# A change to a kernel

A Trainium2 kernel in raw Bass. Each change is traced through the code before it is run; then its result is given, and at the end why.

## The inputs

From the reference program:

~~~python
D_MODEL = 1024
BATCH = 1
SEQ = 256
DEPTH = 2
N_MIXERS = 3
RET_HEADS = 4
RET_QK_DIM = D_MODEL // RET_HEADS
RET_V_DIM = 2 * D_MODEL // RET_HEADS
RET_CHUNK = 256
S5_WIDTH = D_MODEL
S5_GROUP = 16
S5_GROUPS = S5_WIDTH // S5_GROUP
S5_STATE = 64
S5_CHUNK = 1024
S5_DT_MIN = 1e-3
S5_DT_MAX = 1e-1
MOBA_HEADS = 8
MOBA_HEAD_DIM = D_MODEL // MOBA_HEADS
MOBA_BLOCK = 256
MOBA_TOPK = 3
MOBA_Q_CHUNK = 32
D_FF = 3584
N_EXPERTS = 8
TOP_K = 2
MOE_BLOCK = 256
NORM_EPS = 1e-6
NEG_INF = -1e30
kernel_name = 'hybrid_retention_s5_moba_moe_trunk'
~~~

The reference program's inputs, by name, type and shape:

~~~text
x: float32 [1, 256, 1024]
norm_mix: float32 [2, 1024]
norm_ffn: float32 [2, 1024]
norm_final: float32 [1024]
ret_w_in: float32 [1, 1024, 6144]
ret_gn: float32 [1, 2048]
ret_w_out: float32 [1, 2048, 1024]
s5_w_in: float32 [1, 1024, 1024]
s5_a_re: float32 [1, 64, 64]
s5_a_im: float32 [1, 64, 64]
s5_log_step: float32 [1, 64]
s5_b_re: float32 [1, 64, 64, 16]
s5_b_im: float32 [1, 64, 64, 16]
s5_c_re: float32 [1, 64, 16, 64]
s5_c_im: float32 [1, 64, 16, 64]
s5_d: float32 [1, 1024]
s5_w_out: float32 [1, 1024, 2048]
moba_w_in: float32 [0, 1024, 3072]
moba_w_out: float32 [0, 1024, 1024]
ffn_w_gate: float32 [1, 1024, 3584]
ffn_w_up: float32 [1, 1024, 3584]
ffn_w_down: float32 [1, 3584, 1024]
moe_router: float32 [1, 1024, 8]
moe_w_gate: float32 [1, 8, 1024, 3584]
moe_w_up: float32 [1, 8, 1024, 3584]
moe_w_down: float32 [1, 8, 3584, 1024]
~~~

## The kernel

This version passes the check below. Parts that the changes do not touch are left out, as marked.

~~~python
import math
from contextlib import ExitStack
import numpy as np
import concourse.bass as bass
from concourse import mybir
F32 = mybir.dt.float32
F32R = mybir.dt.float32r
I32 = mybir.dt.int32
ALU = mybir.AluOpType
ACT = mybir.ActivationFunctionType
AX_X = mybir.AxisListType.X
P = 128
D = 1024
SEQ = 256
TT = SEQ // P
KT = D // P
EPS = 1e-6
HEADS = 4
# ... lines 19 to 22 left out
STEP = 4
KEPT = SEQ // STEP
QUARTERS = 4
QPAIRS = PAIRS // QUARTERS
QKT = KT // QUARTERS
FF = 3584
FC = 512
STEPS = FF // FC
FT = FC // P
# ... lines 32 to 43 left out
U_BANK = (0, 4, 4, 4)
TERMS = 2 * QKT * KEPT
MOE_U0 = S5_U0 + S5_IN_UNITS + S5_OUT_UNITS
# ... lines 47 to 51 left out
C_IDENT = 0
C_EVEN = C_IDENT + P
C_ODD = C_EVEN + 1
C_EPS = C_ODD + 1
# ... lines 56 to 62 left out
C_ONES = C_TRI + P
# ... lines 64 to 77 left out
def constants():
    c = np.zeros((P, C_COLS), np.float32)
    key = np.arange(P)[:, None].astype(np.float64)
    query = np.arange(SEQ)[None, :].astype(np.float64)
# ... lines 82 to 115 left out
def trunk(nc, A, consts, out):
    with ExitStack() as ctx:
        def sem(name):
            return ctx.enter_context(nc.semaphore(name))
# ... lines 120 to 127 left out
        H_OFF = SMALL + 5120
        resid = place("residual", [TT, D], F32, H_OFF)
        hn = place("normed_rows", [TT, D], F32, H_OFF + 8192)
# ... lines 131 to 138 left out
        W_OFF = K_OFF + 28672
# ... lines 140 to 142 left out
        act_rows = place("act_rows", [TT, FC], F32, W_OFF + 20480)
        qk_t = place("q_and_k_transposed", [2, 2, SEQ], F32, W_OFF + 24576)
# ... lines 145 to 203 left out
        ssq = small("sum_of_squares", [TT])
# ... lines 205 to 207 left out
        rstd = small("rstd", [TT])
        rstd_sq = small("rstd_squared", [TT])
        rstd_row = small("rstd_of_columns", [SEQ])
        rstd_diag = [place(f"rstd_diagonal{i}", [TT, P], F32, offset) for i, offset in enumerate((W_OFF + 24576, 12288))]
        bn_s = small("bn_stats", [TT, 6])
        bn_a = small("bn_mean_var", [TT, 2])
        hstd = small("head_std", [TT])
        hrstd = small("head_rstd", [TT])
# ... lines 216 to 249 left out
        PS = ctx.enter_context(nc.psum_tensor("PS", [P, 8, 512], F32))
        ident = cst[:, C_IDENT:C_IDENT + P]
        iota = cst[:, C_IOTA:C_IOTA + P]
        tri = cst[:, C_TRI:C_TRI + P]
        ones = cst[:, C_ONES:C_ONES + P]
        eps = cst[:, C_EPS:C_EPS + 1]
# ... lines 256 to 269 left out
        used = sem("units_used")
        x_landed = [sem(f"x_landed{t}") for t in range(TT)]
        c_landed = sem("first_constants_landed")
        c2_landed = sem("constants_landed")
# ... lines 274 to 280 left out
        moe_landed = sem("moe_params_landed")
        fin_landed = sem("final_gain_landed")
        resid_ready = sem("residual_ready")
# ... lines 284 to 289 stand in the diff
        diag_ready = sem("rstd_diagonal_ready")
        row_done = sem("rstd_row_done")
        glu0_done = sem("glu_last_unit_tile0_done")
        ssq0_done = sem("ssq0_done")
        ssq1_done = sem("ssq1_done")
# ... lines 295 to 300 left out
        xlo_ready = sem("x_lo_ready")
        qk_copied = sem("q_k_copied")
# ... lines 303 to 308 left out
        hstd_done = sem("head_std_done")
        y_normed = sem("y_normed")
        yt_done = sem("y_transposed_done")
        yt_hi = sem("y_transposed_hi")
        yt_lo = sem("y_transposed_lo")
# ... lines 314 to 347 left out
        st_re_ready = sem("states_re_ready")
        st_im_ready = sem("states_im_ready")
# ... lines 350 to 442 left out
        def _(sp):
            for t in range(TT):
                sp.dma_start(resid[:, t, :], A["x"][0, t * P:(t + 1) * P, :]).then_inc(x_landed[t], 16)
# ... lines 446 to 449 left out
            def load(n, kt, src, e=None):
                if is_spare(n, e):
                    signal = spare_landed[n - SPARE_U0]
                    if n == SPARE_U0:
                        sp.wait_ge(resid_ready, 3)
                        sp.wait_ge(used, MOE_U0)
                else:
                    signal = landed[ring_number(n, e) % RAW]
                    if n >= RAW:
                        last = n - RAW
                        if is_first(e):
                            r = ring_number(n, e) - RAW
                            if is_lent(r):
                                if n == S5_OUT_U0 + RAW - LENT:
                                    sp.wait_ge(bt_done, 2 * QUARTERS)
                                    sp.wait_ge(direct_done, QUARTERS)
                                else:
                                    sp.wait_ge(sy_done, QUARTERS)
# ... lines 468 to 473 left out
            for n, (kt, src) in enumerate(static_sources()):
                load(n, kt, src)
                if n == 3:
                    sp.dma_start(cst[:, C_FIRST:C_LOADED], consts[:, C_FIRST:C_LOADED]).then_inc(c2_landed, 16)
# ... lines 478 to 515 left out
            for ready, t in ((out0_ready, 0), (out1_ready, 1)):
                sp.wait_ge(ready, 1)
                sp.dma_start(out[0, t * P:(t + 1) * P, :], hn[:, t, :]).then_inc(stored, 16)
            sp.wait_ge(stored, 16 * TT)
        @block.gpsimd
        def _(pool):
            n_self = [0]
            def link(ins):
                n_self[0] += 1
                ins.then_inc(pool_self, 1)
                pool.wait_ge(pool_self, n_self[0])
            def tt(o, a, b, op):
                link(nc.gpsimd.tensor_tensor(o, a, b, op))
# ... lines 529 to 610 left out
            for i in range(STEP):
                w = [f.unsqueeze(2).to_broadcast([P, PAIRS, GROUP_W]) for f in (wr, wi)]
                if i == STEP - 1:
                    pool.wait_ge(decayed, HEADS)
# ... lines 615 to 632 left out
            pool.wait_ge(used, FFN_U0 + 1)
# ... lines 634 to 664 left out
            pool.wait_ge(used, S5_U0)
            for i in range(2):
                nc.gpsimd.memset(ct[i][:, :, :, :, :], 0.0).then_inc(ct_zero, 1)
            for qt in range(QUARTERS):
                if qt + 1 < QUARTERS:
                    pad_b(qt + 1)
                if qt < QUARTERS - 1:
# ... lines 672 to 676 left out
                    nc.gpsimd.tensor_tensor(x_im, x_im, turned[:, :], ALU.add).then_inc(st_im_ready, 1)
                    pool.wait_ge(st_im_ready, qt + 1)
            pool.wait_ge(last_im_ready, 1)
# ... lines 680 to 705 left out
            for t in range(TT):
                for j in range(2):
                    pool.indirect_dma_start(to_slots, bass.IndirectOffsetOnAxis(ap=pair_i[:, 0, j, t:t + 1], axis=0),
                                            hn[:, t, :], None).then_inc(rows_sent, 16)
# ... lines 710 to 737 left out
        def _(act):
            n_self = [0]
            def link(ins):
                n_self[0] += 1
                ins.then_inc(act_self, 1)
                act.wait_ge(act_self, n_self[0])
            def copy(o, i):
                return nc.scalar.activation(o, i, ACT.Copy)
# ... lines 746 to 748 left out
            def split_hi(n, e=None):
# ... lines 750 to 754 left out
                if n >= SPLIT:
                    act.wait_ge(used, count(n - SPLIT + 1, e, FFN_UNITS))
                copy(w_hi[:, n % SPLIT, :], raw_unit(n, e)).then_inc(hi_ready, 1)
            def norm_rows():
# ... lines 759 to 762 left out
                nc.scalar.activation(hn[:, 0, :], resid[:, 0, :], ACT.Square, accum_out=ssq[:, 0:1]).then_inc(ssq0_done, 1)
                act.wait_ge(ssq0_done, 1)
                act.wait_ge(ssq1_done, 1)
                act.wait_ge(x_landed[1], 16)
                nc.scalar.activation(std[:, :], ssq[:, :], ACT.Sqrt, scale=1.0 / D, bias=eps).then_inc(std_done, 1)
            def norm_later(i):
                load_sqrt()
                act.wait_ge(sum0_ready, i)
                nc.scalar.activation(hn[:, 0, :], resid[:, 0, :], ACT.Square, accum_out=ssq[:, 0:1]).then_inc(ssq0_done, 1)
                norm_split(i)
                act.wait_ge(resid_ready, i)
                nc.scalar.activation(hn[:, 1, :], resid[:, 1, :], ACT.Square, accum_out=ssq[:, 1:2]).then_inc(ssq1_done, 1)
                act.wait_ge(ssq0_done, i + 1)
                act.wait_ge(ssq1_done, i + 1)
                nc.scalar.activation(std[:, :], ssq[:, :], ACT.Sqrt, scale=1.0 / D, bias=eps).then_inc(std_done, 1)
            def norm_split(i, banks=range(KT // 2)):
                gain = (gains[:, 0:KT], gains[:, 2 * KT:3 * KT], gains[:, KT:2 * KT])[i]
                act.wait_ge(gains_ready, 1)
                for bank in banks:
                    act.wait_ge(xt_done, KT // 2 * i + bank + 1)
                    for j in range(2):
                        kt = 2 * bank + j
                        ins = nc.scalar.activation(xt_hi[:, kt, :], PS[:, bank, j * SEQ:(j + 1) * SEQ], ACT.Copy,
                                                   scale=gain[:, kt:kt + 1])
                    ins.then_inc(xhi_ready, 1)
            def dense():
                for i in range(FFN_UNITS):
                    for s in range(STEPS):
                        f0 = ffn_first(s)
                        if i in (6, 7) and s == 0:
                            act.wait_ge(c_turned, 1)
                            for g in range(2):
                                h = slice(STATES * g, STATES * (g + 1))
                                for j in (i - 6,):
                                    turned_c = PS[h, 4 + 2 * j:6 + 2 * j, :].rearrange("p a (m g n) -> p (a m) g n", g=2, n=GROUP_W)
                                    nc.scalar.activation(c_pow[h, 0, j, :, :], turned_c[:, :, g, :], ACT.Copy,
                                                         scale=1.0 - 2 * j).then_inc(c_copied, 1)
# ... lines 800 to 802 left out
                        if i == f0 + 7:
                            act.wait_ge(mult_done, s + 1)
                            if s > 1:
                                act.wait_ge(used, FFN_U0 + ffn_first(s - 1) + 6)
                            copy(by_f_tile(ht_hi[s % 2]), act_cols).then_inc(act_hi, 1)
                    if i >= AHEAD:
                        split_hi(FFN_U0 + i)
            def ffn(u0, s0, tts, e=None, each=None):
                silu_at = {ffn_first(s) + 4: s for s in range(STEPS)}
                evac_at = {7 if s == 0 else 41 if s == STEPS - 1 else 6 * s + 6: s for s in range(STEPS)}
                for i in range(FFN_UNITS):
                    if i in silu_at:
                        s = s0 + silu_at[i]
                        act.wait_ge(used, count(u0 + ffn_first(silu_at[i]) + 2, e, FFN_UNITS))
# ... lines 817 to 831 left out
            copy(gains[:, :], PS[:, 7, 0:7 * KT]).then_inc(gains_ready, 1)
            norm_split(0, range(2))
            act.wait_ge(landed[0], 16)
            copy(w_hi[:, 0, 0:UNIT // 2], raw[:, 0, 0:UNIT // 2]).then_inc(first_hi_half, 1)
            copy(w_hi[:, 0, UNIT // 2:UNIT], raw[:, 0, UNIT // 2:UNIT]).then_inc(hi_ready, 1)
# ... lines 837 to 841 left out
            def evac_yt(h):
                act.wait_ge(yt_done, h + 1)
                for ft in range(FT):
# ... lines 845 to 855 stand in the diff
                    ins = nc.scalar.activation(gated[:, t, :], PS[:, t, :], ACT.Silu, scale=rstd[:, t:t + 1])
                ins.then_inc(g_silu, 1)
            for h in range(HEADS):
                f0 = ret_first(h)
                last = RET_UNITS if h == HEADS - 1 else ret_first(h + 1)
                for n in range(f0, last):
                    if n == 3:
                        act.wait_ge(ar_done, 1)
                        nc.scalar.activation(par_in[q, 0, :], p1[q, :], ACT.Exp).then_inc(mag_done, 1)
                        act.wait_ge(angle_done, 1)
                        nc.scalar.activation(par_in[q, 1, :], p2[q, :], ACT.Sin, scale=0.5).then_inc(sin_done, 1)
# ... lines 867 to 878 stand in the diff
                            act.wait_ge(y_normed, h - 1)
                        gate_silu()
                    if h == 1 and n == f0 + 2:
                        act.wait_ge(par_t, 1)
                        copy(par[:, :, :], PS[:, 4, 0:5 * PAIRS].rearrange("p (a m) -> p a m", a=5)).then_inc(par_ready, 1)
                    if h == HEADS - 1 and n == f0 + 8:
                        act.wait_ge(used, f0 + 6)
                        act.wait_ge(y_normed, h)
# ... lines 887 to 893 stand in the diff
            for i in range(2):
                split_hi(FFN_U0 + i)
# ... lines 896 to 903 left out
            def copy_b(q, a):
# ... lines 905 to 910 left out
                copy(to, rows).then_inc(bt_copied, 1)
# ... lines 912 to 921 left out
            def copy_direct(q):
# ... lines 923 to 927 left out
                copy(to, rows).then_inc(direct_ready, 1)
            def magnitudes(q):
# ... lines 930 to 934 left out
                copy(mag_t[q % 2][:, :, 1:KEPT], mag4[:, c].unsqueeze(2).to_broadcast([P, QPAIRS, KEPT - 1])).then_inc(mag_ready, 1)
                copy(mag_t[q % 2][:, :, 0:1], cst[:, C_ZERO:C_ZERO + 1].unsqueeze(1).to_broadcast([P, QPAIRS, 1])).then_inc(mag_ready, 1)
# ... lines 937 to 940 left out
            def gelu_hi(q):
                act.wait_ge(gelu_done, q + 1)
                act.wait_ge(used, S5_OUT_U0)
                k = slice(2 * q, 2 * q + 2)
                copy(xt_hi[:, k, :], u_t[:, k, :]).then_inc(xhi_ready, 1)
# ... lines 946 to 977 left out
            for n in range(7, S5_IN_UNITS + S5_OUT_UNITS):
                if n == 10:
                    act.wait_ge(used, S5_U0 + 7)
                    nc.scalar.activation(glu_gate[:, :, :], PS[:, 0:2, :], ACT.Sigmoid).then_inc(glu_sig, 1)
                split_hi(S5_U0 + n)
            split_hi(MOE_U0)
            act.wait_ge(used, S5_U0 + 11)
            act.wait_ge(glu_read, 1)
            nc.scalar.activation(glu_gate[:, :, :], PS[:, 4:6, :], ACT.Sigmoid).then_inc(glu_sig, 1)
            split_hi(MOE_U0 + 1)
            load_sqrt()
            act.wait_ge(resid0_ready, 1)
# ... lines 990 to 997 stand in the diff
            act.wait_ge(hnt_done, 2)
            copy(hn_t[:, 1, 0:KT // 2, :], PS[:, 2, :].rearrange("p (b c) -> p b c", c=P)).then_inc(hnt_copied[1], 1)
            act.wait_ge(top_done, 1)
            for t in range(TT):
                nc.scalar.activation(r_exp[:, t, :], logit[:, t, :], ACT.Exp, bias=neg_top[:, t:t + 1]).then_inc(exp_done, 1)
            for half, (there, ready) in enumerate(((half_gathered, half_hi_ready), (gathered, xg_hi_ready))):
                act.wait_ge(there, 1)
                for kt in range(4 * half, 4 * half + 4):
                    ins = nc.scalar.activation(xg_hi[:, kt, :], PS[:, 2 + half, kt % 4 * P:(kt % 4 + 1) * P], ACT.Copy,
                                               scale=gains[:, 3 * KT + kt:3 * KT + kt + 1])
                ins.then_inc(ready, 1)
            split_hi(MOE_U0 + 2)
            def gather_hi(g):
                act.wait_ge(gathered, g)
                copy(xg_hi[:, :, :], PS[:, 2:4, :].rearrange("p a (b c) -> p (a b) c", c=SLOTS)).then_inc(xg_hi_ready, 1)
            def y_out(p, e):
                act.wait_ge(used, count(MOE_U0 + (p * EXPERTS + 1) * FFN_UNITS, e, FFN_UNITS))
                if not (isinstance(e, int) and e == 0 and p == 0):
                    act.wait_ge(y_sent, count(16 + 16 * (EXPERTS - 1) * p, e, 16))
                copy(y_rows[:, 0:512], PS[:, 4, :]).then_inc(y0_copied, 1)
            def last_y_out():
                act.wait_ge(first_half_done, 1)
                act.wait_ge(y_sent, 16 + 16 * LAST)
                copy(y_rows[:, 0:512], PS[:, 4, :]).then_inc(y0_copied, 1)
            def experts(p):
# ... lines 1023 to 1027 left out
                def expert(e, first, last):
                    def each(i):
                        if i == 2 and not first:
                            y_out(p, e - 1)
                        if i == 19 and last and p == 0:
                            act.wait_ge(put_t_done, 1)
                            copy(put_g[:, :, :], PS[:, 6, 0:2 * P].rearrange("p (a b) -> p a b", a=2)).then_inc(put_ready, 1)
# ... lines 1035 to 1053 left out
            for i, (t, dh) in enumerate(last_halves):
                act.wait_ge(sum_ready, i + 1)
                nc.scalar.activation((slot_rows, back[0][0])[t][:, dh * 512:dh * 512 + 512], half_of(resid, t, dh), ACT.Square,
                                     accum_out=ssq_half[:, dh, t:t + 1]).then_inc(squares_done, 1)
            act.wait_ge(rest_ready, 1)
            act.wait_ge(squares_done, 4)
            for t in range(TT):
                ins = nc.scalar.activation(std[:, t:t + 1], ssq_half[:, 1, t:t + 1], ACT.Sqrt, scale=1.0 / D,
                                           bias=first_mean[:, t:t + 1])
# ... lines 1063 to 1065 left out
            nc.scalar.activation(hn[:, 1, :], hn[:, 1, :], ACT.Copy, scale=rstd[:, 1:2]).then_inc(out1_ready, 1)
        @block.vector
        def _(dve):
            n_self = [0]
            def link(ins):
                n_self[0] += 1
                ins.then_inc(dve_self, 1)
                dve.wait_ge(dve_self, n_self[0])
            def tt(o, a, b, op):
                return nc.vector.tensor_tensor(o, a, b, op)
            def split_lo(n, e=None):
                dve.wait_ge(hi_ready, count(n + 1, e, FFN_UNITS))
                tt(w_lo[:, n % SPLIT, :], raw_unit(n, e), w_hi[:, n % SPLIT, :].bitcast(F32),
                   ALU.subtract).then_inc(lo_ready, 1)
            def norm_rows():
                dve.wait_ge(x_landed[1], 16)
                nc.vector.scalar_tensor_tensor(out=hn[:, 1, :], in0=resid[:, 1, :], scalar=1.0, in1=resid[:, 1, :],
                                               op0=ALU.mult, op1=ALU.mult, accum_out=ssq[:, 1:2]).then_inc(ssq1_done, 1)
# ... lines 1084 to 1089 stand in the diff
                tt(resid[:, 0, :], resid[:, 0, :], PS[:, 4:6, :].rearrange("p a b -> p (a b)"), ALU.add).then_inc(sum0_ready, 1)
                dve.wait_ge(part_done, 2 * i)
                tt(resid[:, 1, 0:512], resid[:, 1, 0:512], PS[:, 6, :], ALU.add)
                dve.wait_ge(used, n)
                tt(resid[:, 1, 512:D], resid[:, 1, 512:D], PS[:, 7, :], ALU.add).then_inc(resid_ready, 1)
                norm_split(i)
                dve.wait_ge(std_done, i + 1)
                nc.vector.reciprocal(rstd[:, :], std[:, :]).then_inc(rstd_done, 1)
# ... lines 1098 to 1104 left out
            def by_token(rows, n):
                return rows.rearrange("p (n t) -> p n t", n=n), rstd_row[:, :].unsqueeze(1).to_broadcast([P, n, SEQ])
            def norm_split(i, banks=range(KT // 2)):
                gain = (gains[:, 0:KT], gains[:, 2 * KT:3 * KT], gains[:, KT:2 * KT])[i]
                dve.wait_ge(gains_ready, 1)
                for bank in banks:
# ... lines 1111 to 1116 left out
                    ins.then_inc(xlo_ready, 1)
            def dense():
                for i in range(FFN_UNITS):
                    for s in range(STEPS):
                        f0 = ffn_first(s)
                        if i == f0 + 4:
                            dve.wait_ge(used, FFN_U0 + f0 + 2)
                            if s:
                                dve.wait_ge(up_read, s)
                            for t in range(TT):
                                gate, row = by_token(PS[:, t, :], 2)
                                ins = tt(gated[:, t, :].rearrange("p (n t) -> p n t", n=2), gate, row, ALU.mult)
                            ins.then_inc(gate_scaled, 1)
                        if i == f0 + 6:
                            dve.wait_ge(silu_done, s + 1)
                            dve.wait_ge(used, FFN_U0 + f0 + 4)
# ... lines 1133 to 1135 left out
                            tt(act_rows[:, :, :], gated[:, :, :], PS[:, TT:2 * TT, :], ALU.mult).then_inc(up_read, 1)
                            dve.wait_ge(up_read, s + 1)
                            rows, row = by_token(act_rows[:, :, :].rearrange("p t f -> p (t f)"), FT)
                            tt(rows, rows, row, ALU.mult).then_inc(mult_done, 1)
# ... lines 1140 to 1146 left out
            def ffn(u0, s0, tts, e=None, each=None):
                mult_at = {ffn_first(s) + 6: s for s in range(STEPS)}
                evac_at = {7 if s == 0 else 41 if s == STEPS - 1 else 6 * s + 6: s for s in range(STEPS)}
                for i in range(FFN_UNITS):
                    if i in mult_at:
                        s = s0 + mult_at[i]
                        dve.wait_ge(silu_done, count(s + 1, e, STEPS))
                        dve.wait_ge(used, count(u0 + ffn_first(mult_at[i]) + 4, e, FFN_UNITS))
                        if s > STEPS:
                            dve.wait_ge(act_t_done, count(s - STEPS, e, STEPS))
                        tt(act_rows[:, 0:tts, :], gated[:, 0:tts, :], PS[:, tts:2 * tts, :], ALU.mult).then_inc(mult_done, 1)
# ... lines 1158 to 1165 left out
                    if each:
                        each(i)
                    if i < AHEAD:
# ... lines 1169 to 1174 stand in the diff
            tt(w_lo[:, 0, 0:UNIT // 2], raw[:, 0, 0:UNIT // 2], w_hi[:, 0, 0:UNIT // 2].bitcast(F32),
               ALU.subtract).then_inc(first_lo_half, 1)
            dve.wait_ge(hi_ready, 1)
# ... lines 1178 to 1180 left out
            split_lo(1)
            def take_v():
                dve.wait_ge(rstd_sq_ready, 1)
# ... lines 1184 to 1186 left out
            def decay(h):
                dve.wait_ge(scores_done, h + 1)
                if h == 0:
                    dve.wait_ge(c2_landed, 16)
                c = C_DECAY + h * SEQ
                tt(scores[:, 0:SEQ], PS[:, 2, 0:SEQ], cst[:, c:c + SEQ], ALU.mult)
                tt(scores[:, SEQ:SEQ + P], PS[:, 2, SEQ:SEQ + P], cst[:, c:c + P], ALU.mult).then_inc(decayed, 1)
            def group_norm(h):
                dve.wait_ge(y_done, h + 1)
                for t in range(TT):
                    link(nc.vector.bn_stats(bn_s[:, t, :], PS[:, 3 - t, :]))
                for t in range(TT):
                    ins = nc.vector.bn_aggr(bn_a[:, t, :], bn_s[:, t, :])
# ... lines 1200 to 1206 stand in the diff
                dve.wait_ge(g_silu, h + 1)
                tt(act_rows[:, :, :], act_rows[:, :, :], gated[:, :, :], ALU.mult).then_inc(y_normed, 1)
            def evac_yt(h):
                dve.wait_ge(yt_hi, h + 1)
                for ft in range(FT):
# ... lines 1212 to 1218 stand in the diff
                for n in range(f0, last):
                    if n == 3:
                        dve.wait_ge(den_done, 1)
                        nc.vector.reciprocal(p6[0:PAIRS, :], p4[0:PAIRS, :]).then_inc(rden_done, 1)
                    if h and n == f0:
                        decay(h - 1)
                    if h and n == f0 + 1:
# ... lines 1226 to 1231 stand in the diff
                    if h == HEADS - 1 and n == f0 + 8:
                        decay(h)
                    if h == HEADS - 1 and n == f0 + 9:
                        group_norm(h)
                    if n >= 2:
                        split_lo(n)
                if h == 0:
                    dve.wait_ge(used, f0 + 4)
# ... lines 1240 to 1258 left out
            def gelu_lo(q):
                k = slice(2 * q, 2 * q + 2)
                dve.wait_ge(xhi_ready, 3 * (KT // 2) + q + 1)
                tt(xt_lo[:, k, :], u_t[:, k, :], xt_hi[:, k, :].bitcast(F32), ALU.subtract).then_inc(xlo_ready, 1)
            def by_strip(t):
                return t.rearrange("p (a i s) -> p a i s", a=QKT, i=4)
            def states_of(q, within=None):
# ... lines 1266 to 1290 left out
                tt(x_re, x_re, tmp, ALU.subtract).then_inc(st_re_ready, 1)
                if q == QUARTERS - 1:
                    dve.wait_ge(st_re_ready, q + 1)
                    tt(x_im, im, cos, ALU.mult)
                    link(tt(tmp, re, sin, ALU.mult))
                    tt(x_im, x_im, tmp, ALU.add).then_inc(last_im_ready, 1)
# ... lines 1297 to 1300 left out
            def scale_u(c):
                dve.wait_ge(used, S5_U0 + c + 1)
                u, row = by_token(PS[:, U_BANK[c], :], 2)
                tt(u_t[:, 2 * c:2 * c + 2, :], u, row, ALU.mult).then_inc(u_copied, 1)
# ... lines 1305 to 1320 left out
            split_lo(S5_U0 + 6)
            add_y(3)
            gelu_lo(3)
            for n in range(7, S5_IN_UNITS + S5_OUT_UNITS):
                if n == 11:
                    dve.wait_ge(glu_sig, 1)
                    dve.wait_ge(used, S5_U0 + 8)
# ... lines 1328 to 1341 stand in the diff
            nc.vector.reciprocal(rstd[:, :], std[:, :]).then_inc(rstd_done, 1)
            dve.wait_ge(rstd_done, 4)
            dve.wait_ge(c2_landed, 16)
            dve.wait_ge(logits_done, 1)
            for t in range(TT):
                link(nc.vector.tensor_scalar(logit[:, t, :], PS[:, 6, t * EXPERTS:(t + 1) * EXPERTS], rstd[:, t:t + 1], None,
# ... lines 1348 to 1368 left out
            link(nc.vector.scalar_tensor_tensor(out=key[:, :, :], in0=PS[:, 6, 32:32 + TT * EXPERTS].rearrange("p (t e) -> p t e", t=TT),
                                                scalar=1.0, in1=chosen[:, :, :], op0=ALU.add, op1=ALU.mult))
# ... lines 1371 to 1376 stand in the diff
            first_lo = ((hn0_ready, half_hi_ready, half_lo_ready), (hn1_ready, xg_hi_ready, xg_lo_ready))
            for t, (row_ready, there, ready) in enumerate(first_lo):
                nc.vector.scalar_tensor_tensor(out=hn[:, t, :], in0=resid[:, t, :], scalar=rstd[:, t:t + 1], in1=gain_row[:, :],
# ... lines 1380 to 1414 left out
            def y_out(p, e):
                dve.wait_ge(used, count(MOE_U0 + (p * EXPERTS + 1) * FFN_UNITS, e, FFN_UNITS))
# ... lines 1417 to 1419 left out
            def last_y_out():
                dve.wait_ge(used, MOE_U0 + EXPERTS * FFN_UNITS)
# ... lines 1422 to 1477 left out
            tt(hn[:, 1, :], resid[:, 1, :], final_gain[:, :], ALU.mult).then_inc(scaled_ready, 1)
            dve.wait_ge(std_done, 5)
            nc.vector.reciprocal(rstd[:, :], std[:, :]).then_inc(rstd_done, 1)
# ... lines 1481 to 1484 left out
        def _(pe):
            def mm(o, l, r, start, stop):
                return nc.tensor.matmul(o, l, r, start=start, stop=stop)
# ... lines 1488 to 1493 left out
            def rows_unit(n, half, banks, x_hi, x_lo, e=None, norm_i=None):
# ... lines 1495 to 1504 left out
                ins.then_inc(used, 1)
            def cols_unit(n, bank, norm_i=None, between=None):
# ... lines 1507 to 1520 left out
                ins.then_inc(used, 1)
# ... lines 1522 to 1542 left out
            def out_unit(n, half, tts, a_hi, a_lo, first, last, e=None):
# ... lines 1544 to 1546 left out
                for k in range(2):
                    ft = 2 * half + k
                    for t in range(tts):
                        for dh in range(2):
                            c = slice(dh * 512, dh * 512 + 512)
                            ins = product3(PS[:, out_bank(t, dh), :], a_hi[:, t, ft, :], a_lo[:, t, ft, :],
                                           hi[:, k, c], lo[:, k, c], first and ft == 0, last and ft == FT - 1)
                ins.then_inc(used, 1)
            def plain_x():
                for t in range(TT):
                    pe.wait_ge(x_landed[t], 16)
                    for kt in range(KT):
                        c = kt % 2 * SEQ + t * P
# ... lines 1560 to 1566 stand in the diff
                    for kt in range(KT):
                        c = kt % 2 * SEQ + t * P
                        ins = nc.tensor.transpose(PS[:, kt // 2, c:c + P], resid[:, t, kt * P:(kt + 1) * P], ident)
                        if t and kt % 2:
                            ins.then_inc(xt_done, 1)
            def rstd_to_columns(i, bank):
                pe.wait_ge(diag_ready, i)
                for t in range(TT):
                    ins = mm(PS[:, bank, t * P:(t + 1) * P], ones, rstd_diag[i - 1][:, t, :], True, True)
# ... lines 1576 to 1582 stand in the diff
                        ins = nc.tensor.transpose(PS[:, bank, ft * P:(ft + 1) * P],
                                                  act_rows[:, t, ft * P:(ft + 1) * P], ident)
                return ins
            def f_cols_unit(n, half, first_bank, norm_i=None):
# ... lines 1587 to 1598 left out
                ins.then_inc(used, 1)
# ... lines 1600 to 1668 left out
                    last_unit(u0 + FFN_UNITS - 1, ht_hi[(STEPS - 1) % 2], ht_lo[(STEPS - 1) % 2])
                else:
                    down(STEPS - 1, 1, FFN_UNITS - 1)
# ... lines 1672 to 1689 stand in the diff
                for half in range(2):
                    if half:
                        split_ready(0)
                    else:
                        pe.wait_ge(first_lo_half, 1)
                    for j in range(2):
                        o = PS[:, 0, j * SEQ:(j + 1) * SEQ]
                        c = slice(j * P, (j + 1) * P)
                        for kt in range(4 * half, 4 * half + 4):
                            x_ready(0, kt)
                            mm(o, hi[:, kt, c], xt_hi[:, kt, :], kt == 0 and j == 0, False)
                            mm(o, hi[:, kt, c], xt_lo[:, kt, :], False, False)
                            ins = mm(o, lo[:, kt, c], xt_hi[:, kt, :], False, kt == KT - 1 and j == 1)
                ins.then_inc(used, 1)
            def turn_y(h):
# ... lines 1705 to 1712 stand in the diff
                f0 = ret_first(h)
                if h:
                    pe.wait_ge(g_silu, h)
                if h:
                    cols_unit(f0, 0)
                else:
                    first_unit()
# ... lines 1720 to 1730 stand in the diff
                for dt_i in range(2):
                    mm(PS[:, 2, 0:SEQ], qk_t[:, 1, dt_i, 0:P], qk_t[:, 0, dt_i, :], dt_i == 0, dt_i == 1)
                for dt_i in range(2):
                    ins = mm(PS[:, 2, SEQ:SEQ + P], qk_t[:, 1, dt_i, P:SEQ], qk_t[:, 0, dt_i, P:SEQ], dt_i == 0, dt_i == 1)
# ... lines 1735 to 1740 left out
                mm(PS[:, 2, :], scores[:, SEQ:SEQ + P], v_rows[:, 1, :], False, True).then_inc(y_done, 1)
                if h:
                    head_out(h - 1, 1, f0 + 7)
                if h == 0:
                    pe.wait_ge(par_done, 1)
                    for i in range(5):
                        ins = nc.tensor.transpose(PS[:, 4, i * PAIRS:(i + 1) * PAIRS], par_in[0:PAIRS, i, :],
                                                  cst[0:PAIRS, C_IDENT:C_IDENT + PAIRS])
# ... lines 1749 to 1760 stand in the diff
                for j in range(2):
                    for i in range(STEP):
                        ins = nc.tensor.transpose(PS[:, bank + j, i * P:(i + 1) * P],
                                                  b_pad[:, i, j, 4 * a:4 * a + 4, :].rearrange("p m n -> p (m n)"), ident)
# ... lines 1765 to 1783 left out
            def s5_in(q):
                pe.wait_ge(u_copied, q + 1)
                pe.wait_ge(direct_ready, q + 1)
                for a in range(QKT):
                    pe.wait_ge(bt_copied, 2 * q + a + 1)
                    k = QKT * q + a
                    for j in range(2):
                        for i in range(STEP):
                            for s in range(4):
                                c = (j * QKT + a) * KEPT
                                o = PS[:, s, c + (1 if i else 0):c + KEPT]
                                u = u_t[strip(s), k, STEP - i:SEQ - i:STEP] if i else u_t[strip(s), k, 0:SEQ:STEP]
                                ins = mm(o, bt[strip(s), a, j, i, :], u, i == 0, i == STEP - 1)
                ins.then_inc(bu_done, 1)
# ... lines 1798 to 1808 stand in the diff
                    for i in range(STEP - 1):
# ... lines 1810 to 1817 stand in the diff
                                         False, a == QKT - 1 and l == STEP - 1 and j == 1)
                ins.then_inc(sy_done, 1)
            def last_part(n):
# ... lines 1821 to 1823 left out
                for t, done in enumerate((glu0_done, used)):
# ... lines 1825 to 1829 left out
            def out_part(n, half, bank):
                pe.wait_ge(xlo_ready, 3 * (KT // 2) + 2 * half + 2)
                rows_unit(n, half, (bank, bank + 1), xt_hi, xt_lo)
            cols_unit(S5_U0, 0, 2, between=lambda: rstd_to_columns(2, 1))
            for q in range(QUARTERS):
                if q:
                    cols_unit(S5_U0 + q, U_BANK[q], between=lambda: turn_b(q, 0, 6))
                direct_terms(q)
                if q:
# ... lines 1839 to 1845 stand in the diff
            n = S5_OUT_U0
            pe.wait_ge(bu_read, QUARTERS)
            out_part(n, 0, 0)
            s5_out(QUARTERS - 1)
# ... lines 1850 to 1867 left out
            for t in range(TT):
# ... lines 1869 to 1871 left out
                for kt in range(KT):
                    for i in range(4):
                        tokens = slice(32 * i, 32 * i + 32)
# ... lines 1875 to 1881 stand in the diff
            mm(PS[:, 6, 32:32 + EXPERTS], tri, chosen[:, 0, :], True, True)
            mm(PS[:, 6, 40:40 + EXPERTS], ones, chosen[:, 0, :], True, False)
            mm(PS[:, 6, 40:40 + EXPERTS], tri, chosen[:, 1, :], False, True).then_inc(rank_done, 1)
            idle_work(4, 4)
            def turned(kt):
                return PS[:, 2 + kt // 4, kt % 4 * P:(kt % 4 + 1) * P]
            def gather_first():
# ... lines 1889 to 1895 left out
                mm(PS[:, 6, 64:64 + EXPERTS], ones, chosen[:, 1, :], False, True).then_inc(counted, 1)
# ... lines 1897 to 1967 left out
~~~

## The check

Each version is built for the chip and then run in the instruction-level simulator with its race detector on. The run must end, and the outputs must be finite and agree with the reference within bounds. A version can fail by a data race, a semaphore race, a deadlock, NaN or inf, wrong values, a read of memory that it has not written, or a refusal by the build. The simulator fills memory that was never written with NaN and refuses most reads of bytes that still belong to an earlier tile. The race detector takes semaphore waits and drains, with what follows from them, as order. Queue order serves between TensorE's matmuls and transposes, except in the row-tile case below; on another engine it does not order a compute instruction's write after an earlier compute instruction's read, whatever the distance. It also counts as data races, when nothing orders them, two engines on one PSUM bank and 32-partition quadrant, reads included; two matmuls from different row tiles of one tiling mode into one bank and quadrant; and two Pool instructions in which different Q7 cores both read or both write the same 16 partitions, the cores being counted from each operand's start partition. A wait on an engine's compute instruction covers its earlier compute instructions. Most reads of SBUF or PSUM bytes last written under another tensor's name are refused, padding included.

## Change 1, to the kernel above

~~~diff
--- before.py
+++ after.py
@@ -284,6 +284,9 @@
         last_im_ready = sem("last_states_im_ready")
         rstd_sq_ready = sem("rstd_squared_ready")
         first_lo_half = sem("first_lo_half")
+        warm_ready = sem("warm_rows_ready")
+        q_scaled = sem("q_scaled")
+        first_row_done = sem("first_rstd_row_done")
         part_done = sem("last_products_part_done")
         sum0_ready = sem("residual0_of_norm_ready")
         gate_scaled = sem("gate_scaled")
@@ -845,11 +848,6 @@
                     ins = nc.scalar.activation(ht_hi[0][:, :, ft, :], PS[:, 2:4, ft * P:(ft + 1) * P], ACT.Copy,
                                                scale=g_gn[:, h * FT + ft:h * FT + ft + 1])
                 ins.then_inc(yt_hi, 1)
-            def head_std():
-                act.wait_ge(rstd_sq_ready, 1)
-                for t in range(TT):
-                    ins = nc.scalar.activation(hstd[:, t:t + 1], bn_a[:, t, 1:2], ACT.Sqrt, scale=rstd_sq[:, t:t + 1], bias=eps)
-                ins.then_inc(hstd_done, 1)
             def gate_silu():
                 act.wait_ge(rstd_done, 1)
                 for t in range(TT):
@@ -867,12 +865,12 @@
                         nc.scalar.activation(par_in[q, 2, :], p2[q, :], ACT.Sin).then_inc(sin_done, 1)
                     if h and n == f0 + 1:
                         act.wait_ge(bn_done, h)
-                        head_std()
+                        nc.scalar.activation(hstd[:, :], bn_a[:, :, 1], ACT.Sqrt, bias=eps).then_inc(hstd_done, 1)
                     if h and n == f0 + 3:
                         evac_yt(h - 1)
                     if n == f0 + 4:
                         act.wait_ge(used, f0 + 2)
-                        copy(qk_t[:, :, :, :], PS[:, 0:2, :].rearrange("p a (b c) -> p a b c", b=2)).then_inc(qk_copied, 1)
+                        copy(qk_t[:, 1, :, :], PS[:, 1, :].rearrange("p (b c) -> p b c", b=2)).then_inc(qk_copied, 1)
                     if h and n == f0:
                         act.wait_ge(used, ret_first(h - 1) + 6)
                         if h > 1:
@@ -887,7 +885,7 @@
                         gate_silu()
                     if h == HEADS - 1 and n == f0 + 9:
                         act.wait_ge(bn_done, HEADS)
-                        head_std()
+                        nc.scalar.activation(hstd[:, :], bn_a[:, :, 1], ACT.Sqrt, bias=eps).then_inc(hstd_done, 1)
                     if n >= 2:
                         split_hi(n)
             evac_yt(HEADS - 1)
@@ -990,8 +988,6 @@
             nc.scalar.activation(hn[:, 0, :], resid[:, 0, :], ACT.Square, accum_out=ssq[:, 0:1]).then_inc(ssq0_done, 1)
             act.wait_ge(hnt_done, 1)
             copy(hn_t[:, 0, :, :], PS[:, 0:2, :].rearrange("p a (b c) -> p (a b) c", c=P)).then_inc(hnt_copied[0], 1)
-            act.wait_ge(resid_ready, 3)
-            nc.scalar.activation(hn[:, 1, :], resid[:, 1, :], ACT.Square, accum_out=ssq[:, 1:2]).then_inc(ssq1_done, 1)
             act.wait_ge(ssq0_done, 4)
             act.wait_ge(ssq1_done, 4)
             nc.scalar.activation(std[:, :], ssq[:, :], ACT.Sqrt, scale=1.0 / D, bias=eps).then_inc(std_done, 1)
@@ -1084,6 +1080,8 @@
                 dve.wait_ge(std_done, 1)
                 nc.vector.reciprocal(rstd[:, :], std[:, :]).then_inc(rstd_done, 1)
                 dve.wait_ge(rstd_done, 1)
+                for t in range(TT):
+                    nc.vector.tensor_scalar(act_rows[:, t, 0:P], ident, rstd[:, t:t + 1], None, ALU.mult)
                 tt(rstd_sq[:, :], rstd[:, :], rstd[:, :], ALU.mult).then_inc(rstd_sq_ready, 1)
             def norm_later(i, n):
                 dve.wait_ge(part_done, 2 * i - 1)
@@ -1169,6 +1167,7 @@
                         continue
                     split_lo(u0 + i, e)
             nc.vector.memset(unused[:, :], 1.0).then_inc(unused_set, 1)
+            nc.vector.memset(act_rows[:, 0, SEQ:SEQ + P], 1.0).then_inc(warm_ready, 1)
             norm_rows()
             norm_split(0, range(2))
             dve.wait_ge(first_hi_half, 1)
@@ -1200,7 +1199,6 @@
                 ins.then_inc(bn_done, 1)
                 dve.wait_ge(hstd_done, h + 1)
                 link(nc.vector.reciprocal(hrstd[:, :], hstd[:, :]))
-                link(tt(hrstd[:, :], hrstd[:, :], rstd[:, :], ALU.mult))
                 for t in range(TT):
                     link(nc.vector.tensor_scalar(act_rows[:, t, :], PS[:, 3 - t, :], bn_a[:, t, 0:1], hrstd[:, t:t + 1],
                                                  ALU.subtract, ALU.mult))
@@ -1212,7 +1210,8 @@
                     ins = nc.vector.scalar_tensor_tensor(
                         out=ht_lo[0][:, :, ft, :], in0=PS[:, 2:4, ft * P:(ft + 1) * P], scalar=g_gn[:, h * FT + ft:h * FT + ft + 1],
                         in1=ht_hi[0][:, :, ft, :].bitcast(F32), op0=ALU.mult, op1=ALU.subtract)
-                ins.then_inc(yt_lo, 1)
+                    if ft % 2:
+                        ins.then_inc(yt_lo, 1)
             for h in range(HEADS):
                 f0 = ret_first(h)
                 last = RET_UNITS if h == HEADS - 1 else ret_first(h + 1)
@@ -1226,6 +1225,13 @@
                         group_norm(h - 1)
                     if h and n == f0 + 3:
                         evac_yt(h - 1)
+                    if n == f0 + 4:
+                        if h == 0:
+                            dve.wait_ge(first_row_done, 1)
+                            link(nc.vector.tensor_copy(rstd_row[:, :], PS[:, 6, 0:SEQ]))
+                        dve.wait_ge(used, f0 + 1)
+                        query, row = by_token(PS[:, 0, :], 2)
+                        tt(qk_t[:, 0, :, :], query, row, ALU.mult).then_inc(q_scaled, 1)
                     if n == f0 + 6 and h:
                         dve.wait_ge(used, f0 + 4)
                         take_v()
@@ -1328,14 +1334,16 @@
                     link(tt(glu_out[:, :, :], glu_gate[:, :, :], PS[:, 2:4, :], ALU.mult))
                     tt(resid[:, :, 0:512], resid[:, :, 0:512], glu_out[:, :, :], ALU.add).then_inc(glu_read, 1)
                 split_lo(S5_U0 + n)
-            for i in range(2):
-                split_lo(MOE_U0 + i)
+            split_lo(MOE_U0)
             dve.wait_ge(glu_read, 1)
             dve.wait_ge(glu_sig, 2)
             for t, (done, n, ready) in enumerate(((glu0_done, 1, resid0_ready), (used, MOE_U0, resid_ready))):
                 dve.wait_ge(done, n)
                 link(tt(glu_out[:, t, :], glu_gate[:, t, :], PS[:, 6 + t, :], ALU.mult))
                 tt(resid[:, t, 512:D], resid[:, t, 512:D], glu_out[:, t, :], ALU.add).then_inc(ready, 1)
+            dve.wait_ge(resid_ready, 3)
+            nc.vector.scalar_tensor_tensor(out=hn[:, 1, :], in0=resid[:, 1, :], scalar=1.0, in1=resid[:, 1, :],
+                                           op0=ALU.mult, op1=ALU.mult, accum_out=ssq[:, 1:2]).then_inc(ssq1_done, 1)
             dve.wait_ge(hnt_done, 2)
             nc.vector.tensor_copy(hn_t[:, 1, KT // 2:KT, :], PS[:, 3, :].rearrange("p (b c) -> p b c", c=P)).then_inc(hnt1_copied, 1)
             dve.wait_ge(std_done, 4)
@@ -1371,6 +1379,7 @@
             for t in range(TT):
                 ins = nc.vector.tensor_scalar(pick[:, t, :], iota, key[:, t, 0:1], rstd[:, t:t + 1], ALU.is_equal, ALU.mult)
             ins.then_inc(pick_ready, 1)
+            split_lo(MOE_U0 + 1)
             dve.wait_ge(moe_landed, 32)
             dve.wait_ge(ssq0_done, 4)
             dve.wait_ge(ssq1_done, 4)
@@ -1560,7 +1569,6 @@
                         ins = nc.tensor.transpose(PS[:, kt // 2, c:c + P], resid[:, t, kt * P:(kt + 1) * P], ident)
                         if t and kt % 2:
                             ins.then_inc(xt_done, 1)
-                    idle_work(3, 5)
             def plain(i):
                 for t, (ready, n) in enumerate(((sum0_ready, i), (resid_ready, i))):
                     pe.wait_ge(ready, n)
@@ -1576,7 +1584,7 @@
                 ins.then_inc(row_done, 1)
             def x_ready(i, kt):
                 if i is not None and kt % 2 == 0:
-                    pe.wait_ge(xlo_ready, KT // 2 * i + max(2, kt // 2 + 1))
+                    pe.wait_ge(xlo_ready, KT // 2 * i + max(2 if i == 1 else 1, kt // 2 + 1))
             def turn_rows(banks):
                 for t, bank in enumerate(banks):
                     for ft in range(FT):
@@ -1672,18 +1680,21 @@
             def idle_work(n, bank):
                 for _ in range(n):
                     mm(PS[:, bank, 0:P], ident, ident, True, True)
+            pe.wait_ge(warm_ready, 1)
+            for _ in range(6):
+                mm(PS[:, 5, 0:P], act_rows[:, 0, SEQ:SEQ + P], act_rows[:, 0, SEQ:SEQ + P], True, True)
             pe.wait_ge(c_landed, 16)
             plain_x()
             pe.wait_ge(g_landed, 64)
             nc.tensor.transpose(PS[:, 7, 0:7 * KT], gain_rows[0:7 * KT, :],
                                 cst[0:7 * KT, C_IDENT:C_IDENT + 7 * KT]).then_inc(gains_t, 1)
-            idle_work(6, 5)
+            idle_work(4, 5)
             pe.wait_ge(xhi_ready, 1)
-            idle_work(8, 5)
+            idle_work(3, 5)
             pe.wait_ge(xhi_ready, 2)
-            idle_work(6, 5)
+            idle_work(3, 5)
             pe.wait_ge(first_hi_half, 1)
-            idle_work(7, 5)
+            idle_work(3, 5)
             def first_unit():
                 hi = w_hi[:, 0, :].rearrange("p (k n) -> p k n", k=KT)
                 lo = w_lo[:, 0, :].rearrange("p (k n) -> p k n", k=KT)
@@ -1705,8 +1716,8 @@
                 pe.wait_ge(y_normed, h + 1)
                 turn_rows([2, 3]).then_inc(yt_done, 1)
             def head_out(h, half, n):
+                pe.wait_ge(yt_lo, 2 * h + half + 1)
                 if half == 0:
-                    pe.wait_ge(yt_lo, h + 1)
                     pe.wait_ge(par_ready, 1)
                 out_unit(n, half, TT, ht_hi[0], ht_lo[0], h == 0, h == HEADS - 1)
             for h in range(HEADS):
@@ -1720,11 +1731,17 @@
                 if h:
                     turn_y(h - 1)
                 cols_unit(f0 + 1, 1)
+                if h == 0:
+                    pe.wait_ge(rstd_sq_ready, 1)
+                    for t in range(TT):
+                        ins = mm(PS[:, 6, t * P:(t + 1) * P], ones, act_rows[:, t, 0:P], True, True)
+                    ins.then_inc(first_row_done, 1)
                 if h:
-                    pe.wait_ge(yt_lo, h)
+                    pe.wait_ge(yt_lo, 2 * h)
                 for half in range(2):
                     rows_unit(f0 + 2 + half, half, (2, 3), xt_hi, xt_lo)
                 pe.wait_ge(qk_copied, h + 1)
+                pe.wait_ge(q_scaled, h + 1)
                 for half in range(2):
                     rows_unit(f0 + 4 + half, half, (0, 1), xt_hi, xt_lo)
                 pe.wait_ge(v_copied, h + 1)
@@ -1749,12 +1766,11 @@
                     ins.then_inc(par_t, 1)
             turn_y(HEADS - 1)
             idle_work(10, 0)
-            pe.wait_ge(yt_hi, HEADS)
-            idle_work(3, 0)
             head_out(HEADS - 1, 0, RET_UNITS - 2)
+            pe.wait_ge(yt_lo, 2 * HEADS)
             closing_unit(RET_UNITS - 1, ht_hi[0], ht_lo[0])
             plain(1)
-            idle_work(16, 4)
+            idle_work(9, 4)
             dense()
             def turn_b(q, a, bank):
                 pe.wait_ge(b_ready, 4 * q + 4)
@@ -1798,11 +1814,6 @@
             def s5_out(q):
                 if q:
                     pe.wait_ge(sy_added, q)
-                pe.wait_ge(st_re_ready, q + 1)
-                if q == QUARTERS - 1:
-                    pe.wait_ge(last_im_ready, 1)
-                else:
-                    pe.wait_ge(st_im_ready, q + 1)
                 y = PS[:, 5, :].rearrange("p (a c l) -> p a l c", a=QKT, l=STEP)
                 u = u_t[:, QKT * q:QKT * (q + 1), :].rearrange("p a (c l) -> p a l c", l=STEP)
                 for a in range(QKT):
@@ -1810,8 +1821,15 @@
                         for s in range(4):
                             mm(y[strip(s), a, i + 1:STEP, :], direct[q % 2][strip(s), a, i, :], u[strip(s), a, 1:STEP - i, :],
                                a == 0 and i == 0, False)
-                    for l in range(STEP):
-                        for j in range(2):
+                for j in range(2):
+                    if j == 0:
+                        pe.wait_ge(st_re_ready, q + 1)
+                    elif q == QUARTERS - 1:
+                        pe.wait_ge(last_im_ready, 1)
+                    else:
+                        pe.wait_ge(st_im_ready, q + 1)
+                    for a in range(QKT):
+                        for l in range(STEP):
                             for s in range(4):
                                 c = (4 * a + s) * KEPT
                                 ins = mm(y[strip(s), a, l, :], ct[q % 2][:, l, j, a, strip(s)], states[q % 2][:, j, c:c + KEPT],
@@ -1839,7 +1857,7 @@
                     pe.wait_ge(bt_copied, 2 * q + 1)
                     turn_b(q, 1, 6)
                 else:
-                    idle_work(6, 5)
+                    idle_work(3, 5)
                 s5_in(q)
                 if q:
                     s5_out(q - 1)
@@ -1875,7 +1893,7 @@
                         ins = mm(PS[tokens, 6, t * EXPERTS:(t + 1) * EXPERTS], hn_t[:, t, kt, tokens], router[:, kt, :],
                                  kt == 0, kt == KT - 1)
                 if t == 0:
-                    idle_work(5, 4)
+                    idle_work(2, 4)
             ins.then_inc(logits_done, 1)
             idle_work(9, 4)
             pe.wait_ge(chosen_done, 1)
~~~

### Trace

1. The hunks, in order.
- Three semaphores are added: `warm_ready`, `q_scaled`, `first_row_done`.
- ACT `head_std` is replaced by one Sqrt of `bn_a[:, :, 1]`, without `rstd_sq`.
- The ACT copy of q and k becomes a copy of k only, from bank 1.
- The MoE Square of row 1 leaves ACT. DVE takes it over with `hn[:, 1, :]`, `ssq[:, 1:2]`, `ssq1_done`.
- DVE `norm_rows` writes two diagonals into `act_rows[:, t, 0:P]`. A memset fills `act_rows[:, 0, 256:384]`.
- `group_norm` loses a multiply by `rstd`. `yt_lo` rises twice per head.
- DVE copies bank 6 to `rstd_row` and scales q out of bank 0.
- `split_lo(MOE_U0 + 1)` moves after `pick_ready`.
- PE: the `x_ready` threshold changes, idle work is cut, warm matmuls go to bank 5, and a ones-by-diagonal product goes to bank 6. There are new waits on `yt_lo` and `q_scaled`, and `s5_out` is reordered.

2. Arithmetic of the norm. Before, y lacked the query's rstd, so the deviation was sqrt(var·rstd² + eps) and the result was multiplied by rstd. Now `tt(qk_t[:, 0, :, :], query, row, ALU.mult)` puts rstd on q for each token. Hence `hstd` = sqrt(var + eps), and the lost multiply is right. `ones` times a diagonal gives column t·128+p the value rstd[p, t] on every partition, which is the layout `by_token` expects. The values agree.

3. Who wrote the operands of the diagonal product? `act_rows[:, t, 0:P]` is written by DVE before `rstd_sq_ready`, and PE waits for that at 1. The ident that DVE reads lies behind `std_done`, whose ACT Sqrt takes `eps` from the same first columns; ACT's own wait for these is in left-out lines. The warm columns 256:384 are disjoint from columns 0:128 and lie behind `warm_ready`. That half is ordered.

4. The other operand is `ones = cst[:, C_ONES:C_ONES + P]`. `cst` comes in two loads: the first signals `c_landed`, and the second is `cst[:, C_FIRST:C_LOADED]` with `c2_landed`, issued by SP after unit n == 3. Which load holds `C_ONES = C_TRI + P`? The line defining `C_FIRST` is left out. What prints: IDENT, EVEN, ODD and EPS come first and TRI and ONES further on, and DVE waits `c2_landed` both before the decay columns and in the routing section, where `iota` serves `pick`. This points to iota, tri and ones lying in the second load, without proving it.

5. Is PE ordered after the second load when the new product runs? At h = 0 its printed waits are `warm_ready`, `c_landed`, x, gains, `xhi_ready`, `first_hi_half`, `first_lo_half`, the splits of units 0 and 1, and `rstd_sq_ready` ≥ 1. DVE's first printed `c2_landed` wait is in `decay(0)`, after `scores_done` 1, which PE signals later. The DMA page of the Trainium skill states that DMAs through the same engine are not ordered and that only the completion semaphore shows landing, so `landed` of units 0 and 1 says nothing about it. In the earlier code PE's first printed use of `ones` was `rstd_to_columns` after retention, where `decayed` had carried the c2 order across. The change moves the read before that. No printed line closes this; with ones in the second load it is a DMA write against a TensorE read, unordered.

6. Bank 6 and bank 0. The product fills bank 6, `first_row_done` reaches 1, and DVE copies with a link. PE next waits `q_scaled` 1 before units 4 and 5 write banks 0 and 1. For h = 1, DVE waits `used` ≥ f0+1, reads bank 0, then `q_scaled` = 2. The last head gives 4. DVE reaches this at n == f0+4, after splits f0+2 and f0+3, so PE is not held by it: no cycle.

7. `yt_lo`: four ft values, increments at ft 1 and 3. After head 0 it is 2 and after head 3 it is 8. `head_out(h, half)` waits 2h+half+1, just the two ft it reads. The write of banks 2 and 3 waits 2h, and the closing unit 8. All reachable.

8. `x_ready` for i = 0 or 2 now begins at 1. Unit 0 writes bank 0, and `xlo_ready` 1 means DVE has read bank 0, itself after ACT's `xhi_ready`. For i = 2, `rstd_to_columns(2, 1)` writes bank 1, behind `diag_ready` 2. The DVE line raising it is left out, but the diagonal needs the reciprocal that follows `norm_split(2)` on DVE. No collision shows.

9. `ssq1` on DVE: `resid_ready` ≥ 3 is its own increment. The earlier ACT write of `hn[:, 1, :]` and read of `ssq` lie before `std_done` 3, which DVE waited for. ACT waits `ssq1_done` 4. Increments come from DVE, ACT, ACT, DVE, each behind the previous norm's std, so the counts cannot mix.

10. `s5_out`: direct terms for a = 0, i = 0 start each strip and clear its quadrant's bits; later terms add, or overwrite where clear, per the PSUM page of the Trainium skill. Moving j outside keeps every (a, l, j, s) term once. j = 0 waits `st_re_ready` q+1, j = 1 waits `st_im_ready` q+1 or `last_im_ready` at q = 3. The stop flag still falls on the final iterations.

11. `split_lo(MOE_U0 + 1)` comes after `pick_ready` and before `moe_landed`. Routing steps before it need PE matmuls on `hn_t` and `chosen`, not that unit. Warm matmuls write bank 5 with F32 operands, legal as in `idle_work`. What else is placed over `act_rows` early is left out.

12. Weighing. Scaling, banks, counts and S5 order close on printed lines. The riskiest new access is the TensorE read of `ones` for the first rstd row, with no order from `c2_landed` printed. The load is asynchronous and may well have landed by then, so values could look right while the race detector objects. It depends on the left-out place of `C_FIRST`, so doubt remains; the forecast is a data race on the constants tile.

Verdict before the run: it fails with a data race (chance of passing: 42 in 100).

### Result

The version failed with a data race.

~~~text
RaceCondition: Single-core race (core 0)
READ(constants_52) without proper synchronization with prior op WRITE(constants_52) that updates constants_landed to 16, but this READ only waited on constants_landed >= 0. The prior op is SDMA packets on HWDGE queue of SP (qSPDynamicHW) engines 0,1,2,3,4,5,6,7,8,9,10,11,12,13,14,15 (#10 on engine 0).
Prior Instruction I-188 :  SP DMACopy out=[dt.float32@constants_52_set+136:[[1576, 128], [1, 1440]]] in=[dt.float32@in_constants_set+136:[[2600, 128], [1, 1440]]] queue=qSPDynamicHW mode=Copy oob_is_err=True cce_op=AluOpType.bypass single_packet=False ant_dge_precooked=True  update:S[constants_landed]+=16
Current Instruction I-5717 :  PE Matmult wait:S[rstd_squared_ready]>=1 out=[dt.float32@PS_set+3072:[[4096, 128], [1, 128]]] in=[dt.float32@act_rows_66_set:[[1024, 128], [1, 128]], dt.float32@constants_52_set+1416:[[1576, 128], [1, 128]]] start_tensor_calc=True stop_tensor_calc=True tile_size=(128, 128) tile_position=(0, 0) 
~~~

## Trying a fix

Step 5 found this fault. The message settles step 4's doubt: the load covers `constants` columns 136 to 1575, and the Matmult reads `ones` from 1416 into `PS` 3072, bank 6. PE itself must wait for `c2_landed` at 16 there; later printed uses follow `decayed`.

~~~diff
--- before.py
+++ after.py
@@ -1734,4 +1734,5 @@
                 if h == 0:
                     pe.wait_ge(rstd_sq_ready, 1)
+                    pe.wait_ge(c2_landed, 16)
                     for t in range(TT):
                         ins = mm(PS[:, 6, t * P:(t + 1) * P], ones, act_rows[:, t, 0:P], True, True)
~~~

The full count of 16 shows that every byte of the second load has landed, and PE now sees it before reading `ones`. SP issues that load after unit 3, likely without needing anything beyond units 0 and 1, so no cycle is expected. The values do not change. The remaining risk is a second fault hidden behind this one, perhaps in left-out users of bank 6 or `act_rows`, or in the MoE rows. Chance of passing: 77 in 100.

The patched version passed the check.

The run confirms the added wait: the simulator passes the patched version, which was not run on a chip. The patch cures the fault and keeps every part of the change; PE's later work now comes after the second load. Two phrases are too strong: "PE itself must wait" (DVE could wait before raising `rstd_sq_ready`), and "later printed uses follow `decayed`", which guesses at left-out lines, since PE's wait for it is not printed.

## Why change 1 failed

The Trainium skill's DMA page gives the deciding rule: the full count of a load's completion semaphore shows that its data landed. A wait for another, earlier load of the same tensor gives no order. Before the change, PE's first printed use of `ones` came after retention, when PE had used scores that DVE made behind `c2_landed`, an order likely carried by `decayed`.

On a chip the product could read bytes not yet landed and give a wrong rstd row. Whether timing would expose it is not run.

The trace in hindsight. The forecast was right, and by the real cause. Steps 4 and 5 decided it. Some claims are too strong or inexact. Step 5's list of PE's printed waits omits `xlo_ready`, which `x_ready(0, kt)` waits for in `first_unit`; no printed line ties that semaphore to the second load either. The same list counts the split of unit 1 as printed, but any wait for it in `cols_unit` stands in left-out lines. Step 5 also states as fact that `decayed` carried the order to PE, though PE's wait for it is not printed. Step 12 says that the banks close on printed lines, while step 8 needed the unprinted line that raises `diag_ready`. Step 4 rested on the left-out line that defines `C_FIRST`, and said so; the message settles it. Step 3 left ACT's own wait for `eps` open and still called that half ordered, which is too strong; step 11 left other uses of the `act_rows` space open. Two numbers need care: in step 6 the product writes 256 of the 512 columns of bank 6 and does not fill it, and in step 8 the count of 1 holds within each norm, so that for i = 2 the wait begins at `xlo_ready` 9. The patched version keeps those parts unchanged and passes in the simulator. The trace named no second fault, and the run showed none.

To carry over. When a change adds a read of loaded data or moves one earlier, find which load brings those bytes and whether the read is ordered, directly or through another engine, after the full count of that load's own semaphore. A wait for an earlier load of another part of the same tensor does not cover it.
